# Expert gate one-hots: a quarter of the gated columns moved from the Vector engine to the Scalar engine, with the token-row schedule re-paced

A Trainium2 kernel in raw Bass, reviewed for correctness before it was run.

## The reference

~~~python
import jax, jax.numpy as jnp
from jax import lax
import numpy as np
D_MODEL = 1024
BATCH = 1
SEQ = 512
DEPTH = 1
DEC_BATCH = 8
DEC_SEQ = 4
PAST_LEN = 4096
PAGE_SIZE = 128
MIX_WIDTH = 2 * D_MODEL
SSD_WIDTH = MIX_WIDTH // 2
SSD_HEAD_DIM = 64
SSD_HEADS = SSD_WIDTH // SSD_HEAD_DIM
SSD_GROUPS = 2
SSD_STATE = 64
SSD_CHUNK = 128
SSD_CONV_DIM = SSD_WIDTH + 2 * SSD_GROUPS * SSD_STATE
LRU_WIDTH = MIX_WIDTH - SSD_WIDTH
LRU_BLOCKS = 16
LRU_BLOCK_DIM = LRU_WIDTH // LRU_BLOCKS
LRU_C = 8.0
CONV_W = 4
IN_PROJ_DIM = SSD_WIDTH + SSD_CONV_DIM + SSD_HEADS + 2 * LRU_WIDTH
PEER_HEADS = 8
PEER_KEYS = 128
PEER_EXPERTS = PEER_KEYS * PEER_KEYS
PEER_TOPK = 16
PEER_QDIM = 256
PEER_HALF = PEER_QDIM // 2
PEER_BLOCK = 256
PLE_DIM = 256
EPS = 1e-6
kernel_name = 'hymba_ssd_rglru_peer_step'
def rmsnorm(x, g):
    xf = x.astype(jnp.float32)
    out = xf * lax.rsqrt(jnp.mean(xf * xf, axis=-1, keepdims=True) + EPS)
    return (out * g.astype(jnp.float32)).astype(x.dtype)
def causal_conv(x, buf, w, b):
    L = x.shape[1]
    xp = jnp.concatenate([buf.astype(x.dtype), x], axis=1)
    y = b + xp[:, 0:L] * w[0]
    for k in range(1, CONV_W):
        y = y + xp[:, k:k + L] * w[k]
    return y, xp[:, -(CONV_W - 1):]
def segsum(x):
    T = x.shape[-1]
    cs = jnp.cumsum(x, axis=-1)
    diff = cs[..., :, None] - cs[..., None, :]
    mask = jnp.tril(jnp.ones((T, T), dtype=bool))
    return jnp.where(mask, diff, -jnp.inf)
def ssd_chunked(xs, dt, a, bm, cm, h0):
    b, l, H, P = xs.shape
    q = min(SSD_CHUNK, l)
    c = l // q
    rep = H // SSD_GROUPS
    bh = jnp.repeat(bm, rep, axis=2).reshape(b, c, q, H, SSD_STATE)
    ch = jnp.repeat(cm, rep, axis=2).reshape(b, c, q, H, SSD_STATE)
    xdt = (xs * dt[..., None]).reshape(b, c, q, H, P)
    da = (dt * a).reshape(b, c, q, H).transpose(0, 3, 1, 2)
    a_cs = jnp.cumsum(da, axis=-1)
    scores = jnp.einsum('bclhn,bcshn->bhcls', ch, bh) * jnp.exp(segsum(da))
    y_diag = jnp.einsum('bhcls,bcshp->bclhp', scores, xdt)
    decay_states = jnp.exp(a_cs[..., -1:] - a_cs)
    states = jnp.einsum('bclhn,bhcl,bclhp->bchpn', bh, decay_states, xdt)
    states = jnp.concatenate([h0.astype(states.dtype)[:, None], states], axis=1)
    chunk_decay = jnp.exp(segsum(jnp.pad(a_cs[..., -1], ((0, 0), (0, 0), (1, 0)))))
    new_states = jnp.einsum('bhzc,bchpn->bzhpn', chunk_decay, states)
    prev_states, final = new_states[:, :-1], new_states[:, -1]
    y_off = jnp.einsum('bclhn,bchpn,bhcl->bclhp', ch, prev_states, jnp.exp(a_cs))
    return (y_diag + y_off).reshape(b, l, H, P), final
def lru_scan(a_t, bx, h0):
    bx = bx.at[:, 0].add(a_t[:, 0] * h0.astype(bx.dtype))
    def comb(c1, c2):
        a1, b1 = c1
        a2, b2 = c2
        return a1 * a2, a2 * b1 + b2
    _, hs = lax.associative_scan(comb, (a_t, bx), axis=1)
    return hs, hs[:, -1]
def peer(xn, wq, sub_keys, expert_u, expert_v):
    B_, L_, D = xn.shape
    t = xn.reshape(-1, D)
    T = t.shape[0]
    nb = -(-T // PEER_BLOCK)
    t = jnp.pad(t, ((0, nb * PEER_BLOCK - T), (0, 0))).reshape(nb, PEER_BLOCK, D)
    def block(tb):
        n = tb.shape[0]
        qv = (tb @ wq).reshape(n, PEER_HEADS, 2, PEER_HALF)
        s = jnp.einsum('thcd,hckd->thck', qv, sub_keys).astype(jnp.float32)
        s_top, i_top = lax.top_k(s, PEER_TOPK)
        cand = (s_top[:, :, 0, :, None] + s_top[:, :, 1, None, :]).reshape(n, PEER_HEADS, -1)
        cand_idx = (i_top[:, :, 0, :, None] * PEER_KEYS + i_top[:, :, 1, None, :]).reshape(n, PEER_HEADS, -1)
        best, pos = lax.top_k(cand, PEER_TOPK)
        idx = jnp.take_along_axis(cand_idx, pos, axis=-1)
        g = jax.nn.softmax(best, axis=-1).astype(tb.dtype)
        u = expert_u[idx]
        act = jax.nn.gelu(jnp.einsum('td,thkd->thk', tb, u))
        v = expert_v[idx]
        return jnp.einsum('thk,thkd->td', g * act, v)
    out = lax.map(block, t).reshape(-1, D)[:T]
    return out.reshape(B_, L_, D)
def layer(h, p, ssd_h0, ssd_buf, lru_h0, lru_buf, lw):
    b, l, _ = h.shape
    xn = rmsnorm(h, lw['norm_mix'])
    proj = xn @ lw['w_in']
    s1 = SSD_WIDTH
    s2 = s1 + SSD_CONV_DIM
    s3 = s2 + SSD_HEADS
    s4 = s3 + LRU_WIDTH
    z, xbc, dt, gate, xl = jnp.split(proj, [s1, s2, s3, s4], axis=-1)
    xbc, ssd_buf_new = causal_conv(xbc, ssd_buf, lw['conv_ssd_w'], lw['conv_ssd_b'])
    xbc = jax.nn.silu(xbc)
    xs, bm, cm = jnp.split(xbc, [SSD_WIDTH, SSD_WIDTH + SSD_GROUPS * SSD_STATE], axis=-1)
    xs = xs.reshape(b, l, SSD_HEADS, SSD_HEAD_DIM)
    bm = bm.reshape(b, l, SSD_GROUPS, SSD_STATE)
    cm = cm.reshape(b, l, SSD_GROUPS, SSD_STATE)
    dt = jax.nn.softplus(dt + lw['dt_bias'])
    a = -jnp.exp(lw['a_log'])
    y, ssd_h = ssd_chunked(xs, dt, a, bm, cm, ssd_h0)
    y = y + lw['d_skip'][:, None] * xs
    y_ssd = rmsnorm(y.reshape(b, l, SSD_WIDTH) * jax.nn.silu(z), lw['norm_ssd'])
    xl, lru_buf_new = causal_conv(xl, lru_buf, lw['conv_lru_w'], lw['conv_lru_b'])
    xb = xl.reshape(b, l, LRU_BLOCKS, LRU_BLOCK_DIM)
    r_gate = jax.nn.sigmoid(jnp.einsum('blki,kij->blkj', xb, lw['w_rgate']).reshape(b, l, LRU_WIDTH) + lw['b_rgate'])
    i_gate = jax.nn.sigmoid(jnp.einsum('blki,kij->blkj', xb, lw['w_igate']).reshape(b, l, LRU_WIDTH) + lw['b_igate'])
    log_a = -LRU_C * r_gate * jax.nn.softplus(-lw['lru_lambda'])
    a_t = jnp.exp(log_a)
    mult = jnp.sqrt(-jnp.expm1(2.0 * log_a))
    hs, lru_h = lru_scan(a_t, mult * (i_gate * xl), lru_h0)
    y_lru = rmsnorm(hs * jax.nn.gelu(gate), lw['norm_lru'])
    h = h + jnp.concatenate([y_ssd, y_lru], axis=-1) @ lw['w_out']
    h = h + peer(rmsnorm(h, lw['norm_ffn']), lw['peer_wq'], lw['peer_keys'], lw['peer_u'], lw['peer_v'])
    g = jax.nn.sigmoid(rmsnorm(h, lw['norm_ple_gate']) @ lw['w_ple_gate'])
    h = h + rmsnorm((p @ lw['w_ple_proj']) * g, lw['norm_ple_out'])
    return h, ssd_h, ssd_buf_new, lru_h, lru_buf_new
def setup_inputs(seed: int = 0) -> dict:
    key = jax.random.key(seed)
    ks = jax.random.split(key, 40)
    f32 = jnp.float32
    def nrm(k, shape, scale):
        return jax.random.normal(k, shape, f32) * scale
    def gain(k, shape):
        return 1.0 + 0.02 * jax.random.normal(k, shape, f32)
    u_dt = jax.random.uniform(ks[0], (DEPTH, SSD_HEADS), f32)
    dt0 = jnp.exp(u_dt * (np.log(0.1) - np.log(0.001)) + np.log(0.001))
    dt_bias = dt0 + jnp.log(-jnp.expm1(-dt0))
    a_log = jnp.log(jax.random.uniform(ks[1], (DEPTH, SSD_HEADS), f32, minval=1.0, maxval=16.0))
    u_lam = jax.random.uniform(ks[2], (DEPTH, LRU_WIDTH), f32, minval=0.9, maxval=0.999)
    a_base = u_lam ** (1.0 / LRU_C)
    lru_lambda = jnp.log(a_base) - jnp.log1p(-a_base)
    return {
        'x_prompt': nrm(ks[3], (BATCH, SEQ, D_MODEL), 1.0),
        'x_sample': nrm(ks[4], (DEC_BATCH, DEC_SEQ, D_MODEL), 1.0),
        'state_ssd': nrm(ks[5], (DEPTH, DEC_BATCH, SSD_HEADS, SSD_HEAD_DIM, SSD_STATE), 0.5),
        'state_ssd_conv': nrm(ks[6], (DEPTH, DEC_BATCH, CONV_W - 1, SSD_CONV_DIM), 1.0),
        'state_lru': nrm(ks[7], (DEPTH, DEC_BATCH, LRU_WIDTH), 0.5),
        'state_lru_conv': nrm(ks[8], (DEPTH, DEC_BATCH, CONV_W - 1, LRU_WIDTH), 1.0),
        'p_prompt': nrm(ks[9], (DEPTH, BATCH, SEQ, PLE_DIM), 1.0),
        'p_sample': nrm(ks[10], (DEPTH, DEC_BATCH, DEC_SEQ, PLE_DIM), 1.0),
        'norm_mix': gain(ks[11], (DEPTH, D_MODEL)),
        'w_in': nrm(ks[12], (DEPTH, D_MODEL, IN_PROJ_DIM), D_MODEL ** -0.5),
        'conv_ssd_w': nrm(ks[13], (DEPTH, CONV_W, SSD_CONV_DIM), CONV_W ** -0.5),
        'conv_ssd_b': nrm(ks[14], (DEPTH, SSD_CONV_DIM), 0.02),
        'dt_bias': dt_bias,
        'a_log': a_log,
        'd_skip': gain(ks[15], (DEPTH, SSD_HEADS)),
        'norm_ssd': gain(ks[16], (DEPTH, SSD_WIDTH)),
        'conv_lru_w': nrm(ks[17], (DEPTH, CONV_W, LRU_WIDTH), CONV_W ** -0.5),
        'conv_lru_b': nrm(ks[18], (DEPTH, LRU_WIDTH), 0.02),
        'w_rgate': nrm(ks[19], (DEPTH, LRU_BLOCKS, LRU_BLOCK_DIM, LRU_BLOCK_DIM), LRU_BLOCK_DIM ** -0.5),
        'b_rgate': nrm(ks[20], (DEPTH, LRU_WIDTH), 0.02),
        'w_igate': nrm(ks[21], (DEPTH, LRU_BLOCKS, LRU_BLOCK_DIM, LRU_BLOCK_DIM), LRU_BLOCK_DIM ** -0.5),
        'b_igate': nrm(ks[22], (DEPTH, LRU_WIDTH), 0.02),
        'lru_lambda': lru_lambda,
        'norm_lru': gain(ks[23], (DEPTH, LRU_WIDTH)),
        'w_out': nrm(ks[24], (DEPTH, MIX_WIDTH, D_MODEL), MIX_WIDTH ** -0.5),
        'norm_ffn': gain(ks[25], (DEPTH, D_MODEL)),
        'peer_wq': nrm(ks[26], (DEPTH, D_MODEL, PEER_HEADS * PEER_QDIM), D_MODEL ** -0.5),
        'peer_keys': nrm(ks[27], (DEPTH, PEER_HEADS, 2, PEER_KEYS, PEER_HALF), PEER_HALF ** -0.5),
        'peer_u': nrm(ks[28], (DEPTH, PEER_EXPERTS, D_MODEL), D_MODEL ** -0.5),
        'peer_v': nrm(ks[29], (DEPTH, PEER_EXPERTS, D_MODEL), PEER_HEADS ** -0.5),
        'norm_ple_gate': gain(ks[30], (DEPTH, D_MODEL)),
        'w_ple_gate': nrm(ks[31], (DEPTH, D_MODEL, D_MODEL), D_MODEL ** -0.5),
        'w_ple_proj': nrm(ks[32], (DEPTH, PLE_DIM, D_MODEL), PLE_DIM ** -0.5),
        'norm_ple_out': gain(ks[33], (DEPTH, D_MODEL)),
        'norm_final': gain(ks[34], (D_MODEL,)),
    }
def reference(x_prompt, x_sample, state_ssd, state_ssd_conv, state_lru, state_lru_conv,
              p_prompt, p_sample, norm_mix, w_in, conv_ssd_w, conv_ssd_b, dt_bias, a_log,
              d_skip, norm_ssd, conv_lru_w, conv_lru_b, w_rgate, b_rgate, w_igate, b_igate,
              lru_lambda, norm_lru, w_out, norm_ffn, peer_wq, peer_keys, peer_u, peer_v,
              norm_ple_gate, w_ple_gate, w_ple_proj, norm_ple_out, norm_final):
    hp, hs = x_prompt, x_sample
    dt_ = x_prompt.dtype
    sp_ssd, sp_sconv, sp_lru, sp_lconv = [], [], [], []
    ss_ssd, ss_sconv, ss_lru, ss_lconv = [], [], [], []
    for i in range(DEPTH):
        lw = {
            'norm_mix': norm_mix[i], 'w_in': w_in[i],
            'conv_ssd_w': conv_ssd_w[i], 'conv_ssd_b': conv_ssd_b[i],
            'dt_bias': dt_bias[i], 'a_log': a_log[i], 'd_skip': d_skip[i], 'norm_ssd': norm_ssd[i],
            'conv_lru_w': conv_lru_w[i], 'conv_lru_b': conv_lru_b[i],
            'w_rgate': w_rgate[i], 'b_rgate': b_rgate[i], 'w_igate': w_igate[i], 'b_igate': b_igate[i],
            'lru_lambda': lru_lambda[i], 'norm_lru': norm_lru[i], 'w_out': w_out[i],
            'norm_ffn': norm_ffn[i], 'peer_wq': peer_wq[i], 'peer_keys': peer_keys[i],
            'peer_u': peer_u[i], 'peer_v': peer_v[i],
            'norm_ple_gate': norm_ple_gate[i], 'w_ple_gate': w_ple_gate[i],
            'w_ple_proj': w_ple_proj[i], 'norm_ple_out': norm_ple_out[i],
        }
        bp = hp.shape[0]
        hp, a1, a2, a3, a4 = layer(
            hp, p_prompt[i],
            jnp.zeros((bp, SSD_HEADS, SSD_HEAD_DIM, SSD_STATE), dt_),
            jnp.zeros((bp, CONV_W - 1, SSD_CONV_DIM), dt_),
            jnp.zeros((bp, LRU_WIDTH), dt_),
            jnp.zeros((bp, CONV_W - 1, LRU_WIDTH), dt_),
            lw)
        sp_ssd.append(a1); sp_sconv.append(a2); sp_lru.append(a3); sp_lconv.append(a4)
        hs, b1, b2, b3, b4 = layer(hs, p_sample[i], state_ssd[i], state_ssd_conv[i],
                                   state_lru[i], state_lru_conv[i], lw)
        ss_ssd.append(b1); ss_sconv.append(b2); ss_lru.append(b3); ss_lconv.append(b4)
    y_prompt = rmsnorm(hp, norm_final)
    y_sample = rmsnorm(hs, norm_final)
    ssd_state_p = jnp.stack(sp_ssd)
    ssd_conv_p = jnp.stack(sp_sconv)
    lru_state_p = jnp.stack(sp_lru)
    lru_conv_p = jnp.stack(sp_lconv)
    ssd_state_s = jnp.stack(ss_ssd)
    ssd_conv_s = jnp.stack(ss_sconv)
    lru_state_s = jnp.stack(ss_lru)
    lru_conv_s = jnp.stack(ss_lconv)
    return (y_prompt, y_sample, ssd_state_p, ssd_conv_p, lru_state_p, lru_conv_p,
            ssd_state_s, ssd_conv_s, lru_state_s, lru_conv_s)
_drawn_inputs = setup_inputs
def setup_inputs(seed=0):
    import zlib
    import numpy as np
    out = dict(_drawn_inputs(seed))
    spreads = {}
    factors = {'d_skip': 30.441,
     'norm_ssd': 11.352,
     'b_rgate': 8.0,
     'b_igate': 7.396,
     'norm_lru': 11.089,
     'norm_ffn': 10.41,
     'norm_ple_gate': 26.217,
     'norm_ple_out': 18.374,
     'norm_final': 8.122}
    for name, (base, spread) in spreads.items():
        noise = np.random.default_rng([zlib.crc32(name.encode()), seed]).standard_normal(out[name].shape)
        drawn = base * np.exp(spread * noise) if base else spread * noise
        out[name] = __import__('jax').numpy.asarray(drawn.astype(out[name].dtype))
    for name, factor in factors.items():
        out[name] = (out[name] * factor).astype(out[name].dtype)
    return out
~~~

## The kernel before

This version passed the check below.

Parts that the change does not touch are left out, as marked.

~~~python
import concourse.bass as bass
from concourse import mybir
from contextlib import ExitStack
F32 = mybir.dt.float32
F32R = mybir.dt.float32r
BF16 = mybir.dt.bfloat16
U32 = mybir.dt.uint32
ALU = mybir.AluOpType
ACT = mybir.ActivationFunctionType
AX = mybir.AxisListType
ds = bass.ds
P = 128
D = 1024
ND = D // P
NP = 512
NB, LB = 8, 4
T = NP + NB * LB
HT = T // 2
CW = 4
NH, HD, NS, NG = 16, 64, 64, 2
HG = NH // NG
NC = NP // P
NXS = (D + 2 * NG * NS) // P
NXC = NXS + ND
PADP = CW - 1 + NP
PADT = PADP + NB * (CW - 1 + LB)
NCV = PADT - (CW - 1)
EPS = 1e-6
PH, PK, TK = 8, 128, 16
NDB = NC
DT = NP - P
NIT = 2 * PH + PK
HEAD_AT = [0, 6, 12, 18, 34, 40, 46, 52]
LOOK = [29, 63]
QITEM = [n + 2 * s for n in HEAD_AT for s in range(2)]
UITEM = [m for m in range(NIT) if m not in QITEM]
GTK = 32
NGB = DT // GTK
NU = DT // 4
NCD = 80
GCOL = NDB * 64 + TK
IDC = 160
XL0, GA0, ZZ0, XB0, OL0, OS0 = 1, 9, 17, 25, 35, 43
NW = OS0 + ND
XBT = [8, 9] + list(range(ND))
RING_AT = 4 * 512 + 2 * 4 * D + 2 * 4 * ND * T
KP = 256 // P
NEG = -1e30
COLS = {}
# ... lines 50 to 55 left out
NCOL = _at
def halves(ap):
    return ap.rearrange("p (h n) -> p h n", h=2)
def plan(nc, start, *specs):
    r = []
    for name, shape, dt in specs:
# ... lines 62 to 68 left out
class Shared:
    def __init__(self, nc, ctx):
        self.nc, self.ctx, self.named = nc, ctx, {}
        base = (nc.sbuf_base + 63) // 64 * 64
        (self.h, self.ident, self.ones, self.par, self.epsc), self.free = plan(
            nc, base, ("h", [P, ND, T], F32), ("ident", [P, P], F32), ("ones", [P, P], F32),
            ("par", [P, NCOL], F32), ("epsc", [P, 1], F32))
        self.free = (self.free + 63) // 64 * 64
        self.PS = ctx.enter_context(nc.psum_tensor("PS", [P, 8, 512], F32))
    def sem(self, name):
        if name not in self.named:
            self.named[name] = self.ctx.enter_context(self.nc.semaphore(name))
# ... lines 81 to 86 left out
    def norm_act(self, a, r, src, sq, rstd, ready=None, more=0):
        S = self.sem
        for k in range(ND):
            if r * ND + k >= 2:
                a.wait_ge(S("sq_free"), r * ND + k - 1)
            if ready:
                a.wait_ge(S(ready), more + k + 1)
            a.activation(sq[:, k % 2, :], src[:, k, :], ACT.Square).then_inc(S("sq_ready"), 1)
        a.wait_ge(S("sq_free"), (r + 1) * ND)
        if r >= 1:
            a.wait_ge(S("normed"), r * ND)
        a.activation(halves(rstd[:, :]), self.pair(3), ACT.Sqrt, scale=1.0 / D, bias=self.epsc[:, 0:1]
                     ).then_inc(S("root"), 1)
    def norm_pe(self, pe, r, sq):
        S = self.sem
# ... lines 102 to 107 left out
    def norm_dve(self, v, r, src, dst, g, rstd):
        S = self.sem
# ... lines 110 to 115 left out
class Ring:
    def __init__(self, nc, sh, uw, vn, start):
        self.S, self.uw, self.vn = sh.sem, uw, vn
        (self.Rw, self.Rh, self.Rl), self.end = plan(
            nc, start, ("Rw", [P, 4, D], F32), ("Rh", [P, 4, D], F32R), ("Rl", [P, 4, D], F32R))
    def load(self, sp, m):
# ... lines 122 to 138 left out
def mixer(nc, sh, ring, x, wm, par, head, w_rg, w_ig, conv_in, s0, lru0, ssd_p, ssd_s, conv_o, lru_o):
    S, PS, pair, col = sh.sem, sh.PS, sh.pair, sh.col
    h, ident, ones, epsc, par_sb = sh.h, sh.ident, sh.ones, sh.epsc, sh.par
    SL = ND * T * 4
    def at(name, offset, shape, dt=F32):
        return nc.alloc_sbuf_tensor_at(name, shape, dt, offset=offset)
    def after(offset, size):
        return offset + (size + 63) // 64 * 64
    (xl, gg, sq, cin, cout, mask, mask2, TM, nacm, lv, lo_), A2 = plan(
        nc, sh.free, ("xl", [P, ND, T], F32), ("gg", [P, ND, T], F32), ("sq", [P, 2, T], F32),
        ("cin", [P, NXC, NB, CW - 1], F32), ("cout", [P, NXC, 27], F32), ("mask", [P, P], F32),
# ... lines 150 to 153 left out
    AT = A2 + 2 * SL
    A3 = AT + 2 * SL
    (Wr, Whi, Wlo), A4 = plan(nc, A3, ("Wr", [P, 2, ND, P], F32), ("Whi", [P, 2, ND, P], F32R),
                              ("Wlo", [P, 2, ND, P], F32R))
    A5 = A4 + SL
    A6 = A5 + NXS * T * 4
    A7 = after(A6, 4 * PADT * 4)
    (Btok, rstd, AZ, l0, lt, spl, hv, segm, smS, eS, selJ, gmask, dec), end = plan(
        nc, A7, ("Btok", [P, NC, P], F32), ("rstd", [P, T], F32), ("AZ", [NH, 3, 2, 32], F32),
        ("l0", [P, ND, NB], F32), ("lt", [P, 4, NB], F32), ("spl", [P, 2, ND], F32), ("hv", [NH, 4], F32),
# ... lines 164 to 183 left out
    ctmp = at("ctmp", A6 + (2 * PADT * 4 + 31) // 32 * 32, [P, 2, PADT])
    (XZ, CZ, BZ, Ls, xdS, yoS, t1, CBs, CBm), _ = plan(
        nc, AT, ("XZ", [P, ND, 64], F32), ("CZ", [P, NB * 64 + 64], F32), ("BZ", [P, 64], F32),
        ("Ls", [64, HG, 32], F32), ("xdS", [64, HG * HD], F32), ("yoS", [64, HG * HD], F32),
        ("t1", [P, ND, 32], F32), ("CBs", [64, 32], F32), ("CBm", [P, NC, NG, P], F32))
    LA = AT + 14976
    assert _ <= LA, _ - AT
    L = [at("L0", LA, [P, NH, P]), at("L1", LA + 8192, [P, NH, P]),
         at("L2", A2, [P, NH, P]), at("L3", A2 + 8192, [P, NH, P])]
    s0s = at("s0s", LA, [P, HG, NB, HD])
    (xwS, ces), _ = plan(nc, LA + 16384, ("xwS", [64, HG * HD], F32), ("ces", [P, HG, 32], F32))
    assert _ <= A3, _ - A3
    (xdt, xw, ST, stt, BTb), _ = plan(
        nc, A2 + 16384, ("xdt", [P, NH * HD], F32), ("xw", [P, NH * HD], F32), ("ST", [P, 2, HG * HD], F32),
        ("stt", [P, HG * HD], F32), ("BTb", [64, NB, P], F32))
# ... lines 199 to 206 left out
    acsd = nc.dram_tensor("acsd", [NC, NH, P], F32, kind="Internal").ap()
    eacd = nc.dram_tensor("eacd", [NC, NH, P], F32, kind="Internal").ap()
    acss = nc.dram_tensor("acss", [NH, 32], F32, kind="Internal").ap()
    eacss = nc.dram_tensor("eacss", [NH, 32], F32, kind="Internal").ap()
# ... lines 211 to 561 left out
    def scalar(a):
# ... lines 563 to 568 left out
        def conv_in_(i, n):
# ... lines 570 to 583 left out
            if i >= 2:
                a.wait_ge(S("act_c"), 2 * (i - 1))
            a.activation(ctmp[:, s, 0:NCV], xpad[:, s, 0:NCV], ACT.Identity, scale=col("conv_w", chan(i)),
                         bias=col("conv_b", chan(i))).then_inc(S("cv0"), 1)
        def conv_out(i):
            s = i % 2
# ... lines 590 to 598 left out
        def sigmoids(m):
            a.wait_ge(S("rg_mm"), m + 1)
            a.activation(halves(rg[:, m, :]), pair(2), ACT.Sigmoid, bias=col("b_r", m)).then_inc(S("sig"), 1)
            a.activation(halves(ig[:, m, :]), pair(3), ACT.Sigmoid, bias=col("b_i", m)).then_inc(S("sig"), 1)
        def decays(m):
            q = m % 4
            a.wait_ge(S("sig"), 2 * (m + 1))
            if m >= 4:
                a.wait_ge(S("scan"), m - 3)
            a.activation(av[:, q, :], rg[:, m, :], ACT.Exp, scale=spl[:, 0, m:m + 1]).then_inc(S("lav"), 1)
        def tanhs(m):
            a.wait_ge(S("sig"), 2 * (m + 1))
            if m >= 4:
                a.wait_ge(S("scan"), m - 3)
            a.activation(th[:, m % 4, :], rg[:, m, :], ACT.Tanh, scale=spl[:, 1, m:m + 1]).then_inc(S("lth"), 1)
        def root(m):
            a.wait_ge(S("l1ma"), 2 * (m + 1))
            a.activation(th[:, m % 4, :], th[:, m % 4, :], ACT.Sqrt).then_inc(S("lroot"), 1)
        def square(r, k, dst, src):
            a.activation(dst, src, ACT.Square).then_inc(S("sq_ready"), 1)
        def norm_root(r, dst):
            a.wait_ge(S("sq_free"), (r + 1) * ND)
            a.activation(halves(dst), pair(3), ACT.Sqrt, scale=1.0 / D, bias=epsc[:, 0:1]).then_inc(S("root"), 1)
        def exps(c):
            a.wait_ge(S("lmin"), c + 1)
            for hd in range(NH):
                m = a.activation(L[c][:, hd, :], L[c][:, hd, :], ACT.Exp, bias=nacm[:, c, hd:hd + 1])
            m.then_inc(S("lexp"), 1)
        a.preload_act_table(ACT.Sqrt)
# ... lines 628 to 639 left out
        for n in range(1, NW + 1):
# ... lines 641 to 659 left out
            if n == 2:
# ... lines 661 to 664 left out
                a.wait_ge(S("spa"), 2)
                a.activation(dtw[:, 0, :], dtw[:, 0, :], ACT.Exp, scale=-1.0).then_inc(S("spa"), 1)
                a.activation(lv[:, 0, :], lv[:, 0, :], ACT.Exp, scale=-1.0).then_inc(S("spa"), 1)
                a.activation(hv[:, 2:3], hv[:, 1:2], ACT.Exp).then_inc(S("spa"), 1)
            if n == 4:
# ... lines 670 to 699 left out
            if n == 19:
# ... lines 701 to 707 left out
                a.copy(smS[:, :, :], PS[0:64, 5, 0:3 * HG].rearrange("p (q j) -> p q j", q=3)).then_inc(S("tmv"), 1)
                a.mul(nacm[:, :, :], PS[:, 4, 0:NC * NH].rearrange("p (c h) -> p c h", c=NC), -1.0
                      ).then_inc(S("tmv"), 1)
                a.wait_ge(S("tmv"), 2)
# ... lines 712 to 752 left out
            if n == 41:
                a.wait_ge(S("ymm"), NC)
                a.wait_ge(S("yg"), 2 * NC)
                for k in range(ND):
                    a.mul(yh[:, k, 0:NP], xs[:, k, 0:NP], col("norm_ssd", k)).then_inc(S("shl"), 1)
                    a.activation(sq8[:, k, 0:NP], xs[:, k, 0:NP], ACT.Square).then_inc(S("shl"), 1)
            if n == 42:
                a.wait_ge(S("sad"), 5)
                for k in range(ND):
                    a.mul(yh[:, k, NP:T], xs[:, k, NP:T], col("norm_ssd", k)).then_inc(S("shl"), 1)
                a.activation(sq8[:, :, NP:T], xs[:, 0:ND, NP:T], ACT.Square).then_inc(S("sq_ready"), ND)
            if n == 44:
                a.preload_act_table(ACT.Sqrt)
# ... lines 766 to 1125 left out
            if n == NW - 1:
                for m in range(3):
                    ring.lo(v, m)
        ring.lo(v, 3)
    return sync, pool, tensor, scalar, vector
def experts(nc, sh, ring, keys, vn, un):
    S, PS, pair, h, ident = sh.sem, sh.PS, sh.pair, sh.h, sh.ident
    def after_mixer(e):
        for name, n in (("mm", NW), ("ose", 2 * ND), ("out_s", 16 * 3), ("sp_out", 16), ("root", 4)):
            e.wait_ge(S(name), n)
    (gd, dots, coef, idxU, xtok, Xh, Xl), R0 = plan(
        nc, sh.free, ("gd", [P, IDC], F32), ("dots", [P, IDC], F32), ("coef", [P, IDC], F32), ("idxU", [P, IDC], U32),
        ("xtok", [P, D], F32), ("Xh", [P, ND, T], F32R), ("Xl", [P, ND, T], F32R))
    assert R0 <= sh.free + RING_AT
    Rh, Rl = ring.Rh, ring.Rl
    (Ab, ug, yacc, yaccS, xtokS, fold), R0 = plan(
        nc, ring.end, ("Ab", [P, 4, DT], F32), ("ug", [P, 4, D], F32), ("yacc", [P, D], F32), ("yaccS", [P, D], F32),
        ("xtokS", [P, D], F32), ("fold", [P, 32], F32))
    (rstd, qT, kT, tk, tkS, tr, cand, crep, m16, i16, b16, p16), R1 = plan(
        nc, R0, ("rstd_f", [P, T], F32),
        ("qT", [P, 2, T], F32), ("kT", [P, 2 * PH, PK], F32), ("tk", [P, 2, NDB, 2, PK], F32),
        ("tkS", [P, 2, 2, PK], F32), ("tr", [P, NDB + 1, 2, PK], F32), ("cand", [P, NDB + 1, NCD], F32),
        ("crep", [P, NDB + 1, NCD], F32), ("m16", [P, NDB + 1, 2, TK], F32), ("i16", [P, NDB + 1, 2, TK], U32),
        ("b16", [P, NDB + 1, TK], F32), ("p16", [P, NDB + 1, TK], U32))
    (xf,), R2 = plan(nc, R1, ("xf", [P, ND, T], F32))
    (pos, best, itop, itopS, E, tu_u, tu, ab, ij0, gm), e_ = plan(
        nc, R1, ("pos", [P, GCOL], U32), ("best", [P, GCOL], F32), ("itop", [P, NDB, 2, TK, 4], BF16),
        ("itopS", [P, 2, TK], BF16), ("E", [P, 2, TK, 64], BF16), ("tu_u", [P, 2, GCOL], U32),
        ("tu", [P, 5, GCOL], F32), ("ab", [P, 2, GCOL], BF16), ("ij0", [P, 2, 80], F32), ("gm", [P, 2, 17], F32))
    (gs, ijg, iota, iotaX), _ = plan(
        nc, max(R2, e_), ("gs", [P, NDB - 1, 3, P], F32), ("ijg", [P, 3, DT], F32), ("iota", [P, PK], F32),
        ("iotaX", [P, TK, 64], BF16))
    (Aoh, Boh, stg), g_ = plan(
        nc, R0, ("Aoh", [P, 4, 4, PK], F32), ("Boh", [P, 2, 8, PK], F32), ("stg", [P, 2, PK, GTK], F32))
    assert g_ <= max(R2, e_)
    (Aq, Gq0, Hh, Hl), _ = plan(
        nc, R0, ("Aq", [P, 3, 4, DT], F32), ("Gq0", [P, NGB, 8 * GTK], F32),
        ("Hh", [P, 2, 4, DT], F32R), ("Hl", [P, 2, 4, DT], F32R))
    Gq = [Gq0, nc.alloc_sbuf_tensor_at("Gq1", [P, NGB, 8 * GTK], F32, offset=sh.free + 4 * 640 + 4 * D + 4 * ND * T)]
    gates = nc.dram_tensor("gates", [NGB, P, PK, GTK], F32, kind="Internal").ap()
    acts = nc.dram_tensor("acts", [PK, P, DT], F32, kind="Internal").ap()
    VI = NIT
    NALL = NIT + PK
    TURN = 77
    G0 = 79
    GEND = 139
    def need(e, name, v):
        if v > 0:
            e.wait_ge(S(name), v)
    def u_of(m):
        return UITEM.index(m) if m in UITEM else None
    def head_at(n, at):
        return HEAD_AT.index(n - at) if n - at in HEAD_AT else None
    def units_upto(n):
        return min(NU, max(0, (NU * (n - G0 + 1) + GEND - G0) // (GEND - G0 + 1)))
    def units(n):
        return range(units_upto(n - 1), units_upto(n))
    ROWS = [(46, 0), (78, 36), (VI - 1, 120), (NALL - 5, 2 * IDC)]
    def rows_upto(n):
        for (n0, r0), (n1, r1) in zip(ROWS, ROWS[1:]):
            if n <= n1:
                return r0 + max(0, n - n0) * (r1 - r0) // (n1 - n0)
        return 2 * IDC
    def rows(n):
        return range(rows_upto(n - 1), rows_upto(n))
    def sync(sp):
        after_mixer(sp)
        sp.dma_start(kT[:, :, :], keys).then_inc(S("keys_in"), 16)
        def store_act(u):
            sp.wait_ge(S("glu"), u + 1)
            sp.dma_start(acts[u, :, :], Ab[:, u % 4, :]).then_inc(S("as%d" % (u % 4)), 16)
        def store_gates(b):
            sp.wait_ge(S("gev"), 8 * (b + 1))
            sp.dma_start(gates[b, :, :, :], stg[:, b % 2, :, :]).then_inc(S("gw%d" % (b % 2)), 16)
        def load_a(i):
            need(sp, "hlo", i - 2)
            for s in range(4):
                sp.wait_ge(S("as%d" % s), 16 * (i + 1))
            sp.dma_start(Aq[:, i % 3, :, :], acts[4 * i:4 * i + 4, :, :].rearrange("i p t -> p i t")
                         ).then_inc(S("aq%d" % (i % 3)), 16)
        def load_g(o):
            need(sp, "hfd", 2 * o - 2)
            sp.dma_start(Gq[o % 2][:, :, :], gates[:, :, 8 * o:8 * o + 8, :].rearrange("b p i t -> p b (i t)")
                         ).then_inc(S("gq%d" % (o % 2)), 16)
        for m in range(4, NALL + 8):
            n = m - 8
            if n >= 0 and u_of(n) is not None:
                store_act(u_of(n))
            for j in units(n):
                if j % 8 == 7:
                    store_gates(j // 8)
            if m == NIT + 6:
                sp.wait_ge(S("wmm"), NIT)
                load_g(1)
            if m < NALL:
                ring.load(sp, m)
            if n == GEND:
# ... lines 1223 to 1225 left out
                for i in range(3):
                    load_a(i)
            g = m - 7 - VI
            if g >= -2 and g % 4 == 2 and g // 4 + 4 < PK // 4:
                i = g // 4 + 4
                if i % 2 == 0:
                    load_g(i // 2)
                load_a(i)
    def pool(p):
        after_mixer(p)
        p.iota(iotaX[:, :, :], [[1, TK], [0, 64]], base=0, channel_multiplier=0, allow_small_or_imprecise_dtypes=True
               ).then_inc(S("cst"), 1)
        p.iota(iota[:, :], [[1, PK]], base=0, channel_multiplier=0, allow_small_or_imprecise_dtypes=True
               ).then_inc(S("cst"), 1)
        p.memset(yacc[:, :], 0.0).then_inc(S("cst"), 1)
        p.memset(yaccS[:, :], 0.0).then_inc(S("cst"), 1)
        p.wait_ge(S("cst"), 4)
        for r in range(2 * IDC):
            if r % 80 == 0 and r < IDC:
                p.wait_ge(S("idx"), r // 80 + 1)
            need(p, "sdt", r - 3)
            p.indirect_dma_start(out=ug[:, r % 4, :], out_offset=None, in_=un if r < IDC else vn,
                                 in_offset=bass.IndirectOffsetOnAxis(ap=idxU[:, r % IDC:r % IDC + 1], axis=0)
                                 ).then_inc(S("gt%d" % (r % 4)), 16)
    def tensor(pe):
        pe.wait_ge(S("s0d"), 1 + NB)
        pe.wait_ge(S("keys_in"), 16)
        def q_item(m, i):
            q = m % 4
            pe.wait_ge(S("rlo"), m + 1)
            need(pe, "qev", i)
            for k in range(ND):
                if i == 0:
# ... lines 1259 to 1266 left out
        def u_item(m, g):
            q = m % 4
            pe.wait_ge(S("rlo"), m + 1)
            need(pe, "glu", g - 1)
            out = PS[:, g % 2, 0:DT]
            for k in range(ND):
                w = slice(k * P, (k + 1) * P)
# ... lines 1274 to 1277 left out
        def v_item(m):
            q, g = m % 4, m - VI
            pe.wait_ge(S("rlo"), m + 1)
            pe.wait_ge(S("hlo"), g // 4 + 1)
            hh, hl = Hh[:, (g // 4) % 2, g % 4, :], Hl[:, (g // 4) % 2, g % 4, :]
            for d in range(ND):
# ... lines 1284 to 1286 left out
                pe.matmul(out, Rh[:, q, w], hl, start=False, stop=False)
                r = pe.matmul(out, Rl[:, q, w], hh, start=False, stop=(g == PK - 1))
                if g == PK - 1:
                    pe.transpose(PS[:, d, 0:P], yacc[:, w], ident[:, :]).then_inc(S("fin"), 1)
            r.then_inc(S("wmm"), 1)
        def token_rows():
            pe.wait_ge(S("root"), 4)
            pe.wait_ge(S("x4"), 1)
            for k in range(ND):
                m = pe.transpose(PS[:, 4 + k // 4, (k % 4) * P:(k % 4 + 1) * P], xf[:, k, 0:P], ident[:, :])
            m.then_inc(S("xt"), 1)
            for k in range(ND):
                m = pe.transpose(PS[:, 6 + k // 4, (k % 4) * P:(k % 4 + 1) * P], ug[:, 0, k * P:(k + 1) * P],
                                 ident[:, :])
            m.then_inc(S("xt"), 1)
        def scores(hd):
            pe.wait_ge(S("qev"), 2 * hd + 2)
            if hd == 0:
                pe.wait_ge(S("xtc"), 4)
            need(pe, "tkc", 4 * hd)
            q = hd % 4
            for s in range(2):
                for b in range(NDB):
                    m = pe.matmul(PS[:, 4 + 2 * s, b * PK:(b + 1) * PK],
                                  qT[:, s, b * P:(b + 1) * P], kT[:, 2 * hd + s, :], start=True, stop=True)
                m = pe.matmul(PS[32 * q:32 * q + 32, 5 + 2 * s, 0:PK], qT[:, s, NP:T], kT[:, 2 * hd + s, :],
                              start=True, stop=True)
                m.then_inc(S("scm"), 1)
        def turns():
            pe.wait_ge(S("sx"), 2)
            for b in range(NDB - 1):
                for q in range(3):
                    m = pe.transpose(PS[:, 4 + b, q * P:(q + 1) * P], gs[:, b, q, :], ident[:, :])
                m.then_inc(S("gtp"), 1)
        def gate_unit(j):
            pe.wait_ge(S("ga"), j + 1)
            pe.wait_ge(S("gb"), j // 2 + 1)
            need(pe, "gev", j - 1)
            for u in range(4):
                t = 4 * (j % 2) + u
                out = PS[:, 2 + j % 2, u * PK:(u + 1) * PK]
                m = pe.matmul(out, Boh[:, (j // 2) % 2, t, :], Aoh[:, j % 4, u, :], start=True, stop=True)
            m.then_inc(S("gmm"), 1)
        for n in range(NIT):
            if u_of(n) is None:
                q_item(n, QITEM.index(n))
            else:
                u_item(n, u_of(n))
            if n == 1:
                token_rows()
            if head_at(n, 3) is not None:
                scores(head_at(n, 3))
            if n == TURN:
                turns()
            for j in units(n):
                gate_unit(j)
        pe.wait_ge(S("glu"), PK)
        pe.wait_ge(S("gev"), NU)
        for n in range(NIT, NALL):
            if n == NALL - 1:
                pe.wait_ge(S("sdt"), 2 * IDC)
            v_item(n)
        pe.wait_ge(S("add"), 1)
        for k in range(ND):
            m = pe.matmul(PS[:, 0, 32 * k:32 * k + 32], yaccS[:, k * P:(k + 1) * P], fold[:, :], start=True, stop=True)
        m.then_inc(S("fin"), 1)
    def scalar(a):
        a.wait_ge(S("sq_free"), 4 * ND)
        a.activation(halves(rstd[:, :]), pair(3), ACT.Sqrt, scale=1.0 / D, bias=sh.epsc[:, 0:1]).then_inc(S("root"), 1)
        a.preload_act_table(ACT.Gelu_apprx_tanh)
        def q_out(n, i):
            a.wait_ge(S("wmm"), n + 1)
            need(a, "scm", i - 1)
            a.copy(halves(qT[:, i % 2, :]), pair(1)).then_inc(S("qev"), 1)
        def u_out(n, g):
            a.wait_ge(S("wmm"), n + 1)
            need(a, "as%d" % (g % 4), 16 * (g // 4))
            a.activation(Ab[:, g % 4, :], PS[:, g % 2, 0:DT], ACT.Gelu_apprx_tanh).then_inc(S("glu"), 1)
        def score_out(hd):
            q, r = hd // 4, slice(32 * (hd % 4), 32 * (hd % 4) + 32)
            for s in range(2):
                a.wait_ge(S("scm"), 2 * hd + s + 1)
                need(a, "tkd", hd - 1)
                a.copy(tk[:, hd % 2, :, s, :], PS[:, 4 + 2 * s, :].rearrange("p (b k) -> p b k", b=NDB)
                       ).then_inc(S("tkc"), 1)
                a.copy(tkS[r, q, s, :], PS[r, 5 + 2 * s, 0:PK]).then_inc(S("tkc"), 1)
        def turn_out(b):
            a.wait_ge(S("gtp"), b + 1)
            a.copy(ijg[:, :, b * P:(b + 1) * P], PS[:, 4 + b, 0:3 * P].rearrange("p (q t) -> p q t", q=3)
                   ).then_inc(S("gtc"), 1)
        def gate_out(j):
            b = j // 8
            a.wait_ge(S("gmm"), j + 1)
            if j % 8 == 0 and b >= 2:
                a.wait_ge(S("gw%d" % (b % 2)), 16 * (b // 2))
            a.copy(stg[:, b % 2, :, 4 * (j % 8):4 * (j % 8) + 4].rearrange("p i t -> p t i"),
                   PS[:, 2 + j % 2, :].rearrange("p (t i) -> p t i", t=4)).then_inc(S("gev"), 1)
        def h_hi(i):
            a.wait_ge(S("hfd"), i + 1)
            need(a, "wmm", VI + 4 * (i - 1) if i >= 2 else 0)
            a.copy(Hh[:, i % 2, :, :], Aq[:, i % 3, :, :]).then_inc(S("hhi"), 1)
        def exps(g):
            a.preload_act_table(ACT.Exp)
            a.wait_ge(S("smx"), g + 1)
            a.activation(tu[:, 4, :], tu[:, 4, :], ACT.Exp).then_inc(S("cf"), 1)
            a.preload_act_table(ACT.Gelu_apprx_tanh)
        for k in range(ND):
            a.wait_ge(S("normed"), 3 * ND + k + 1)
            a.copy(Xh[:, k, :], xf[:, k, :]).then_inc(S("xs"), 1)
        a.wait_ge(S("out_s"), 16 * 3)
        for n in range(NIT):
            if u_of(n) is None:
                q_out(n, QITEM.index(n))
            else:
                u_out(n, u_of(n))
            ring.hi(a, n + 4)
            if n == 1:
                for s, dst in enumerate((xtok, xtokS)):
                    a.wait_ge(S("xt"), s + 1)
                    for q in range(2):
                        a.copy(dst[:, q * 512:(q + 1) * 512], PS[:, 4 + 2 * s + q, :]).then_inc(S("xtc"), 1)
            if head_at(n, 4) is not None:
                score_out(head_at(n, 4))
            if n in (LOOK[0] + 1, LOOK[1] + 1):
                exps(LOOK.index(n - 1))
            if n == TURN + 1:
                for b in range(NDB - 1):
                    turn_out(b)
            for j in units(n):
                gate_out(j)
            if n == NIT - 1:
                h_hi(0)
        for n in range(NIT, NALL):
            if n + 4 < NALL:
                ring.hi(a, n + 4)
            g = n - VI
            if g % 4 == 1 and g // 4 + 1 < PK // 4:
                h_hi(g // 4 + 1)
            if rows_upto(n) >= IDC > rows_upto(n - 1):
                a.wait_ge(S("sdt"), IDC)
                a.activation(coef[:, :], dots[:, :], ACT.Gelu_apprx_tanh).then_inc(S("cf"), 1)
    def vector(v):
        v.wait_ge(S("root"), 4)
        v.reciprocal(rstd[:, :], rstd[:, :]).then_inc(S("rst"), 1)
        v.wait_ge(S("rst"), 4)
        def x_lo(k):
            v.wait_ge(S("xs"), k + 1)
            v.tensor_tensor(Xl[:, k, :], xf[:, k, :], Xh[:, k, :].bitcast(F32), ALU.subtract).then_inc(S("xl"), 1)
        for k in range(ND):
            v.scalar_tensor_tensor(out=xf[:, k, :], in0=h[:, k, :], scalar=sh.col("norm_ffn", k), in1=rstd[:, :],
                                   op0=ALU.mult, op1=ALU.mult).then_inc(S("normed"), 1)
            if k >= 1:
                x_lo(k - 1)
        x_lo(ND - 1)
        tc = S("tc")
        LOW = -3.0e38
        ntc = [0]
        def one():
            ntc[0] += 1
            return 1
        def topk(hd, part):
# ... lines 1448 to 1534 left out
        def lookup(g, b):
# ... lines 1536 to 1545 left out
            else:
                e = E[:, :, :, 0:TK]
                v.tensor_tensor(e, ab[:, :, NDB * 64:].unsqueeze(2).broadcast_to([P, 2, TK, TK]),
                                    iotaX[:, :, 0:TK].unsqueeze(1).broadcast_to([P, 2, TK, TK]), ALU.is_equal).then_inc(tc, one())
                v.wait_ge(tc, ntc[0])
                v.tensor_tensor(e, e, itopS[:, :, :].unsqueeze(3).broadcast_to([P, 2, TK, TK]), ALU.mult).then_inc(tc, one())
                v.wait_ge(tc, ntc[0])
                tree(e, ij0[:, :, 64:80])
                v.wait_ge(tc, ntc[0])
                v.scalar_tensor_tensor(out=idxU[:, 80 * g:80 * g + 80], in0=ij0[:, 0, :], scalar=float(PK),
                                           in1=ij0[:, 1, :], op0=ALU.mult, op1=ALU.add).then_inc(tc, one())
        def softmax(g):
            v.wait_ge(S("cf"), g + 1)
            sm = tu[:, 4, :]
            v.tensor_reduce(gm[:, 0, 0:16].rearrange("p (b h) -> p b h", b=NDB),
                                std(sm).rearrange("p b k h -> p b h k"), AX.X, ALU.add).then_inc(tc, one())
            v.tensor_reduce(gm[:, 0, 16:17], sm[:, NDB * 64:], AX.X, ALU.add).then_inc(tc, one())
            v.wait_ge(tc, ntc[0])
            v.reciprocal(gm[:, 1, :], gm[:, 0, :]).then_inc(tc, one())
            v.wait_ge(tc, ntc[0])
            rc = gm[:, 1, 0:16].rearrange("p (b h) -> p b h", b=NDB).unsqueeze(2).broadcast_to([P, NDB, TK, 4])
            v.tensor_tensor(gs[:, :, 2, 64 * g:64 * g + 64].rearrange("p b (k h) -> p b k h", h=4),
                                std(sm)[:, 1:, :, :], rc[:, 1:, :, :], ALU.mult).then_inc(tc, one())
            v.tensor_tensor(gd[:, 80 * g:80 * g + 64].rearrange("p (k h) -> p k h", h=4),
                                sm[:, 0:64].rearrange("p (k h) -> p k h", h=4),
                                gm[:, 1, 0:4].unsqueeze(1).broadcast_to([P, TK, 4]), ALU.mult).then_inc(tc, one())
            v.tensor_scalar(gd[:, 80 * g + 64:80 * g + 80], sm[:, NDB * 64:], gm[:, 1, 16:17], None, ALU.mult).then_inc(tc, one())
            v.wait_ge(tc, ntc[0])
            v.sem_inc(S("idx"), 1)
            v.sem_inc(S("sx"), 1)
        def one_hot_a(j):
            need(v, "gmm", j - 3)
            for u in range(4):
                t = 4 * j + u
                m = v.tensor_scalar(Aoh[:, j % 4, u, :], iota[:, :], ijg[:, 0, t:t + 1],
                                    ijg[:, 2, t:t + 1], ALU.is_equal, ALU.mult)
            m.then_inc(S("ga"), 1)
        def one_hot_b(j):
            need(v, "gmm", 2 * j - 2)
            v.tensor_tensor(Boh[:, j % 2, :, :], iota[:, :].unsqueeze(1).broadcast_to([P, 8, PK]),
                            ijg[:, 1, 8 * j:8 * j + 8].unsqueeze(2).broadcast_to([P, 8, PK]),
                            ALU.is_equal).then_inc(S("gb"), 1)
        def h_full(i):
            v.wait_ge(S("aq%d" % (i % 3)), 16 * (i // 3 + 1))
            v.wait_ge(S("gq%d" % ((i // 2) % 2)), 16 * (i // 4 + 1))
            v.tensor_tensor(Aq[:, i % 3, :, :].rearrange("p i (b t) -> p i b t", b=NGB),
                            Aq[:, i % 3, :, :].rearrange("p i (b t) -> p i b t", b=NGB),
                            Gq[(i // 2) % 2][:, :, (i % 2) * 4 * GTK:(i % 2 + 1) * 4 * GTK]
                            .rearrange("p b (i t) -> p i b t", i=4), ALU.mult).then_inc(S("hfd"), 1)
        def h_lo(i):
            v.wait_ge(S("hhi"), i + 1)
            v.tensor_tensor(Hl[:, i % 2, :, :], Aq[:, i % 3, :, :], Hh[:, i % 2, :, :].bitcast(F32), ALU.subtract
                            ).then_inc(S("hlo"), 1)
        def row(r):
            q, c = r % 4, r % IDC
            own = c % 80 < 64
            v.wait_ge(S("gt%d" % q), 16 * (r // 4 + 1))
            if r < IDC:
                v.tensor_tensor_reduce(ug[:, q, :], ug[:, q, :], (xtok if own else xtokS)[:, :], 1.0, 0.0, ALU.mult,
                                       ALU.add, dots[:, c:c + 1]).then_inc(S("sdt"), 1)
            else:
                y = yacc if own else yaccS
                v.wait_ge(S("sdt"), r)
                v.scalar_tensor_tensor(out=y[:, :], in0=ug[:, q, :], scalar=coef[:, c:c + 1],
                                       in1=y[:, :], op0=ALU.mult, op1=ALU.add).then_inc(S("sdt"), 1)
        v.wait_ge(S("cst"), 4)
        for n in range(NALL):
            if n + 4 < NALL:
                ring.lo(v, n + 4)
            for part in range(6):
# ... lines 1616 to 1635 left out
            if n == 4:
                v.wait_ge(S("xtc"), 4)
            for j in units(n + 2):
                if j % 32 == 0:
                    v.wait_ge(S("gtc"), j // 32 + 1)
                if j % 2 == 0:
                    one_hot_b(j // 2)
                one_hot_a(j)
            g = n - VI
            if n == NIT - 2:
                h_full(0)
            if n == NIT - 1:
                h_lo(0)
            if g >= 0 and g % 4 == 0 and g // 4 + 1 < PK // 4:
                h_full(g // 4 + 1)
            if g >= 0 and g % 4 == 2 and g // 4 + 1 < PK // 4:
                h_lo(g // 4 + 1)
            for r in rows(n):
                if r == IDC:
                    v.wait_ge(S("cf"), 3)
                    v.tensor_tensor(coef[:, :], coef[:, :], gd[:, :], ALU.mult).then_inc(S("cf"), 1)
# ... lines 1657 to 1665 left out
def closing(nc, sh, pT, w_ple, y):
    S, pair, h = sh.sem, sh.pair, sh.h
    (hn, mv, pe_in, W, gbuf, sq, rstd), end = plan(
        nc, sh.free, ("hn", [P, ND, T], F32), ("mv", [P, ND, T], F32), ("pe_in", [P, KP, T], F32),
        ("w_ple_ring", [P, 2, ND + KP, P], F32), ("gbuf", [P, 2, T], F32), ("sq_c", [P, 2, T], F32),
        ("rstd_c", [P, T], F32))
    (xhi, xlo, Whi, Wlo), _ = plan(
        nc, end, ("chi", [P, ND + KP, T], F32R), ("clo", [P, ND + KP, T], F32R),
        ("w_ple_hi", [P, 2, ND + KP, P], F32R), ("w_ple_lo", [P, 2, ND + KP, P], F32R))
    def need(e, name, i, by, k):
        e.wait_ge(S(name), k if i is None else i * by + k)
    def split_hi(a, i, s, n):
        need(a, "wp%d" % s, i, 16, 16 * (n // 2 + 1))
        if n >= 2:
            need(a, "plm", i, 2, n - 1)
        a.copy(Whi[:, s, :, :], W[:, s, :, :]).then_inc(S("cwhi"), 1)
    def split_lo(v, i, s, n):
        need(v, "cwhi", i, 2, n + 1)
        v.tensor_tensor(Wlo[:, s, :, :], W[:, s, :, :], Whi[:, s, :, :].bitcast(F32), ALU.subtract
                        ).then_inc(S("cwlo"), 1)
# ... lines 1686 to 1723 left out
    def scalar(a):
# ... lines 1725 to 1736 left out
        def gate(i, s, n):
            need(a, "plm", i, 2, n + 1)
            need(a, "plp", i, 2, n + 1)
            a.activation(halves(gbuf[:, s, :]), pair(s), ACT.Sigmoid).then_inc(S("plg"), 1)
        with a.Fori(0, ND // 2 - 1) as i:
# ... lines 1742 to 1748 left out
    def vector(v):
# ... lines 1750 to 1758 left out
        def gated(i, s, n):
            need(v, "plg", i, 2, n + 3)
            dst = halves(mv[:, n, :]) if i is None else \
                mv[:, ds(i * 2 + n, 1), :].rearrange("p a (h n) -> p (a h) n", h=2)
# ... lines 1763 to 1803 left out
def layout(i):
# ... lines 1805 to 1836 left out
    d["lru0"] = np.ascontiguousarray(g["state_lru"][0].reshape(NB, ND, P).transpose(2, 1, 0))
    d["keys"] = np.ascontiguousarray(g["peer_keys"][0].reshape(2 * PH, PK, P).transpose(2, 0, 1))
    u = g["peer_u"][0]
    uw = np.empty((NIT, P, ND, P), np.float32)
    uw[QITEM] = tiles(g["peer_wq"][0])
    uw[UITEM] = u.reshape(PK, PK, ND, P).transpose(0, 3, 2, 1)
    d["uw"] = uw
    d["un"], d["vn"] = u, g["peer_v"][0]
# ... lines 1845 to 1848 left out
OUTS = {"y": (P, ND, T), "ssd_p": (P, HG * HD), "ssd_s": (P, HG, NB, HD), "conv_o": (P, NXC, 27),
        "lru_o": (P, ND, 1 + NB)}
def kernel(**inputs):
# ... lines 1852 to 1856 left out
    args = {n: nc.dram_tensor(n, a.shape, mybir.dt.from_np(a.dtype), kind="ExternalInput").ap() for n, a in d.items()}
    args |= {n: nc.dram_tensor(n, s, F32, kind="ExternalOutput").ap() for n, s in OUTS.items()}
# ... lines 1859 to 1872 left out
~~~

## The change

The gate matrices are built from one-hot columns, and the Vector engine builds all four gated columns of each unit. This version gives the fourth column to the Scalar engine: it squares the distance between `iota` and the key index, then applies `Relu` with scale -2·gate and bias gate, which leaves the gate at the matching key and zero elsewhere. A new tile `ijn` holds the gates times -2, and `Asq` holds the squared distances in two slots. The Vector time saved is used to run more gathered rows before the second expert phase, by raising the `ROWS` point at `VI - 1` from 120 to 146.

~~~diff
--- before.py
+++ after.py
@@ -1154,10 +1154,10 @@
         ("tu", [P, 5, GCOL], F32), ("ab", [P, 2, GCOL], BF16), ("ij0", [P, 2, 80], F32), ("gm", [P, 2, 17], F32))
     (gs, ijg, iota, iotaX), _ = plan(
         nc, max(R2, e_), ("gs", [P, NDB - 1, 3, P], F32), ("ijg", [P, 3, DT], F32), ("iota", [P, PK], F32),
         ("iotaX", [P, TK, 64], BF16))
-    (Aoh, Boh, stg), g_ = plan(
-        nc, R0, ("Aoh", [P, 4, 4, PK], F32), ("Boh", [P, 2, 8, PK], F32), ("stg", [P, 2, PK, GTK], F32))
+    (Aoh, Boh, stg, Asq, ijn), g_ = plan(
+        nc, R0, ("Aoh", [P, 4, 4, PK], F32), ("Boh", [P, 2, 8, PK], F32), ("stg", [P, 2, PK, GTK], F32), ("Asq", [P, 2, PK], F32), ("ijn", [P, DT], F32))
     assert g_ <= max(R2, e_)
     (Aq, Gq0, Hh, Hl), _ = plan(
         nc, R0, ("Aq", [P, 3, 4, DT], F32), ("Gq0", [P, NGB, 8 * GTK], F32),
         ("Hh", [P, 2, 4, DT], F32R), ("Hl", [P, 2, 4, DT], F32R))
@@ -1179,9 +1179,9 @@
     def units_upto(n):
         return min(NU, max(0, (NU * (n - G0 + 1) + GEND - G0) // (GEND - G0 + 1)))
     def units(n):
         return range(units_upto(n - 1), units_upto(n))
-    ROWS = [(46, 0), (78, 36), (VI - 1, 120), (NALL - 5, 2 * IDC)]
+    ROWS = [(46, 0), (78, 36), (VI - 1, 146), (NALL - 5, 2 * IDC)]
     def rows_upto(n):
         for (n0, r0), (n1, r1) in zip(ROWS, ROWS[1:]):
             if n <= n1:
                 return r0 + max(0, n - n0) * (r1 - r0) // (n1 - n0)
@@ -1319,8 +1319,9 @@
                     m = pe.transpose(PS[:, 4 + b, q * P:(q + 1) * P], gs[:, b, q, :], ident[:, :])
                 m.then_inc(S("gtp"), 1)
         def gate_unit(j):
             pe.wait_ge(S("ga"), j + 1)
+            pe.wait_ge(S("gaa"), 2 * j + 2)
             pe.wait_ge(S("gb"), j // 2 + 1)
             need(pe, "gev", j - 1)
             for u in range(4):
                 t = 4 * (j % 2) + u
@@ -1373,8 +1374,19 @@
         def turn_out(b):
             a.wait_ge(S("gtp"), b + 1)
             a.copy(ijg[:, :, b * P:(b + 1) * P], PS[:, 4 + b, 0:3 * P].rearrange("p (q t) -> p q t", q=3)
                    ).then_inc(S("gtc"), 1)
+            a.mul(ijn[:, b * P:(b + 1) * P], PS[:, 4 + b, 2 * P:3 * P], -2.0).then_inc(S("gtn"), 1)
+        def one_hot_act(j):
+            t = 4 * j + 3
+            a.wait_ge(S("gtc"), t // P + 1)
+            a.wait_ge(S("gtn"), t // P + 1)
+            need(a, "gmm", j - 3)
+            a.activation(Asq[:, j % 2, :], iota[:, :], ACT.Square, scale=-1.0, bias=ijg[:, 0, t:t + 1]
+                         ).then_inc(S("gaa"), 1)
+            a.wait_ge(S("gaa"), 2 * j + 1)
+            a.activation(Aoh[:, j % 4, 3, :], Asq[:, j % 2, :], ACT.Relu, scale=ijn[:, t:t + 1],
+                         bias=ijg[:, 2, t:t + 1]).then_inc(S("gaa"), 1)
         def gate_out(j):
             b = j // 8
             a.wait_ge(S("gmm"), j + 1)
             if j % 8 == 0 and b >= 2:
@@ -1411,8 +1423,10 @@
                 exps(LOOK.index(n - 1))
             if n == TURN + 1:
                 for b in range(NDB - 1):
                     turn_out(b)
+            for j in units(n + 2):
+                one_hot_act(j)
             for j in units(n):
                 gate_out(j)
             if n == NIT - 1:
                 h_hi(0)
@@ -1574,9 +1588,9 @@
             v.sem_inc(S("idx"), 1)
             v.sem_inc(S("sx"), 1)
         def one_hot_a(j):
             need(v, "gmm", j - 3)
-            for u in range(4):
+            for u in range(3):
                 t = 4 * j + u
                 m = v.tensor_scalar(Aoh[:, j % 4, u, :], iota[:, :], ijg[:, 0, t:t + 1],
                                     ijg[:, 2, t:t + 1], ALU.is_equal, ALU.mult)
             m.then_inc(S("ga"), 1)
~~~

## The check

The check is the build for the chip, then a run in the instruction-level simulator with its race detector on. The run must end, and the outputs must be finite and agree with the reference within bounds. The ways it can end:

A. it passes
B. a data race: two accesses to the same memory (SBUF, PSUM or DRAM) that nothing orders, a PSUM bank conflict among them
C. a semaphore race: a wait that different increments can meet, or an increment or clear that is not ordered with a wait and can change what the wait sees
D. deadlock or hang: instructions wait on each other for ever, whether the build finds the cycle, the simulator stops, or the run times out
E. NaN or inf turns up in an output or on the way
F. wrong values: finite, but they differ from the reference by more than the check allows
G. a read of memory that was never written or still holds another tile's data, or an access out of bounds
H. the build refuses the kernel: no space, an operand or instruction that the hardware rules do not allow, or a check of the builder such as low-precision accumulation
I. the chip stops the program with an error

## The review, before the run

**Scalar program order (least trusted).** The new loop `for j in units(n + 2): one_hot_act(j)` runs two trips ahead of `gate_out`. With NU = 96, G0 = 79 and GEND = 139:
- `units_upto(78)` = (0 + 60)//61 = 0.
- `units_upto(79)` = (96 + 60)//61 = 2.
- So `units(79)` is {0, 1}, and the Scalar engine reaches `one_hot_act(0)` at n = 77.

Its first wait there is `a.wait_ge(S("gtc"), t // P + 1)` with t = 3, so `gtc` must be at least 1. The only visible increment of `gtc` is in `turn_out`. That also runs on the Scalar engine, under `if n == TURN + 1`, at n = 78. At n = 77 that branch is false, so the wait precedes its own producer in one in-order instruction stream. The following `gtn` wait has the same shape.

The Vector engine uses the same `units(n + 2)` lead and also waits on `gtc` at n = 77. That was sound because another engine did the increment. The lead was copied to the engine that produces the data.

The stall spreads:
- Vector stops at n = 77 on `gtc` ≥ 1.
- Tensor finishes `turns()`, but soon needs `glu` values that Scalar no longer produces. `gate_unit(0)` would also wait for `ga` 1 and `gaa` 2.
- Sync stops on `glu` or the ring.

Nothing outside Scalar can raise `gtc`. Running `turn_out` at n = TURN, before the one-hot loop, or giving Scalar a lead of one trip would remove the cycle.

**Other counts.** `gaa` rises twice per unit, and `wait_ge(S("gaa"), 2 * j + 1)` and `2 * j + 2` match that. `ga` is still incremented once per unit, on the third column. Only Scalar increments `gaa` and `gtn`, so no foreign increment can meet a wait.

**Slot reuse.** `Aoh[:, j % 4, 3, :]` is rewritten after `need(a, "gmm", j - 3)`, which means unit j-4 has been consumed. `Asq` has two slots. The square of unit j follows the `Relu` of unit j-2, and the intervening wait on `gaa` ≥ 2j-1 covers that `Relu`'s completion.

**Space and aliasing.** `Aoh`, `Boh` and `stg` take 49152 B. `Asq` adds 1024 and `ijn` 1536, giving 51712 B. R2 lies 35200 + 17408 = 52608 B past R0, so the assert holds.

By the plan's sizes, `Asq` lies over `tu[:, 4, :]` and `ijn` over `ab` and part of `ij0`. Those are last used in lookup and softmax. `softmax` waits on `tc` before it raises `sx`, `turns()` waits for `sx` ≥ 2, and `turn_out` waits for `gtp`. The reuse is ordered.

**Row schedule.** With 146 at n = 143, rows reach 160 at n = 153 (146 + 10·174//124 = 160, from 158 at n = 152). Scalar computes `coef` at n = 153 after `sdt` ≥ 160. Vector needs `cf` ≥ 3 for row 160 at n = 154, so no cycle arises. Row 80 falls at n = 104, after the second index batch.

**Numerics.** The squared distance is an exact integer. At the match the result is g; elsewhere g - 2g·d² ≤ -g, which `Relu` turns into 0. Softmax gates are non-negative. The Trainium skill's "ScalarE: Activation LUTs" says cheap functions such as relu appear in every table set, and that scale and bias may be per-partition pointers.

**PSUM.** The extra `a.mul` in `turn_out` reads the same bank as the copy before it, on the same engine. It adds no new pair of engines. The later gate matmuls use banks 2 and 3, while these reads are in banks 4 to 6.

Chances: A 2%, B 2%, C 1%, D 91%, E 0.5%, F 1%, G 0.5%, H 1.5%, I 0.5%.
Forecast: D.

## The result

The version deadlocked.

~~~text
DeadlockException: Deadlock detected!
simulate(): machine quiescent with 17 timeline(s) still parked — deadlock:
  core 0 I-16087: parked on SemWait { wait: SyncWait { sync_type: semaphore, id: 231, ant_name: Some("gtc"), wait_mode: sem_ge_imm, wait_value: Some(1), wait_reg: None }, receive_overhead_ns: 4 }
  core 0 I-19715: parked on SemWait { wait: SyncWait { sync_type: semaphore, id: 231, ant_name: Some("gtc"), wait_mode: sem_ge_imm, wait_value: Some(1), wait_reg: None }, receive_overhead_ns: 7 }
  core 0 I-19716: parked on DeviceAcquire { device: Engine { engine: DVE, component: WAIT_STAGE }, role: OTHER, parts: DeviceParts { mask: 65535, mode: 0 } }
  core 0 I-19717: parked on DeviceAcquire { device: Engine { engine: DVE, component: WAIT_STAGE }, role: OTHER, parts: DeviceParts { mask: 65535, mode: 0 } }
  core 0 I-19718: parked on DeviceAcquire { device: Engine { engine: DVE, component: WAIT_STAGE }, role: OTHER, parts: DeviceParts { mask: 65535, mode: 0 } }
  core 0 I-19719: parked on DeviceAcquire { device: Engine { engine: DVE, component: WAIT_STAGE }, role: OTHER, parts: DeviceParts { mask: 65535, mode: 0 } }
  core 0 I-19720: parked on DeviceAcquire { device: Engine { engine: DVE, component: WAIT_STAGE }, role: OTHER, parts: DeviceParts { mask: 65535, mode: 0 } }
  core 0 I-19721: parked on DeviceAcquire { device: Engine { engine: DVE, component: WAIT_STAGE }, role: OTHER, parts: DeviceParts { mask: 65535, mode: 0 } }
  core 0 I-19723: parked on DeviceAcquire { device: Engine { engine: DVE, component: WAIT_STAGE }, role: OTHER, parts: DeviceParts { mask: 65535, mode: 0 } }
  core 0 I-19725: parked on DeviceAcquire { device: Engine { engine: DVE, component: WAIT_STAGE }, role: OTHER, parts: DeviceParts { mask: 65535, mode: 0 } }
  core 0 I-19728: parked on DeviceAcquire { device: Engine { engine: DVE, component: ISSUE_QUEUE }, role: OTHER, parts: DeviceParts { mask: 65535, mode: 0 } }
  core 0 I-2005: parked on SemWait { wait: SyncWait { sync_type: semaphore, id: 169, ant_name: Some("sdt"), wait_mode: sem_ge_imm, wait_value: Some(34), wait_reg: None }, receive_overhead_ns: 8 }
  core 0 I-727: parked on SemWait { wait: SyncWait { sync_type: semaphore, id: 135, ant_name: Some("glu"), wait_mode: sem_ge_imm, wait_value: Some(63), wait_reg: None }, receive_overhead_ns: 0 }
  core 0 I-8771: parked on SemWait { wait: SyncWait { sync_type: semaphore, id: 203, ant_name: Some("ga"), wait_mode: sem_ge_imm, wait_value: Some(1), wait_reg: None }, receive_overhead_ns: 12 }
  Core 0: AC
~~~

## The repair

A later version passed the same check. Against the failing version:

~~~diff
--- before.py
+++ after.py
@@ -1418,19 +1418,19 @@
                     for q in range(2):
                         a.copy(dst[:, q * 512:(q + 1) * 512], PS[:, 4 + 2 * s + q, :]).then_inc(S("xtc"), 1)
             if head_at(n, 4) is not None:
                 score_out(head_at(n, 4))
             if n in (LOOK[0] + 1, LOOK[1] + 1):
                 exps(LOOK.index(n - 1))
             if n == TURN + 1:
                 for b in range(NDB - 1):
                     turn_out(b)
-            for j in units(n + 2):
+            for j in units(n + 1):
                 one_hot_act(j)
             for j in units(n):
                 gate_out(j)
             if n == NIT - 1:
                 h_hi(0)
         for n in range(NIT, NALL):
             if n + 4 < NALL:
                 ring.hi(a, n + 4)
             g = n - VI
~~~

## Why

**The fault.** In `scalar(a)`, two parts of the trip body over `n` matter. `turn_out(b)` runs under `if n == TURN + 1`, which is n = 78. Below it stands the new loop `for j in units(n + 2): one_hot_act(j)`.

With NU = 96, G0 = 79 and GEND = 139, `units_upto(78)` is 60 // 61 = 0 and `units_upto(79)` is 156 // 61 = 2. So `units(79)` is {0, 1}, and the Scalar engine reaches `one_hot_act(0)` at n = 77.

In Scalar's stream the waiter therefore comes first, at n = 77: `a.wait_ge(S("gtc"), t // P + 1)` with t = 3, a wait for 1. The holder comes later, at n = 78: the copy in `turn_out`, the only visible increment of `gtc`. Scalar waits for its own later instruction, and no other engine's printed code can release it.

**How the message follows.**
- Two instructions are parked on `gtc` ≥ 1. The waits on `gtc` are in `one_hot_act` on Scalar and in the Vector loop under `if j % 32 == 0`. The instructions numbered just after I-19715 are parked on DVE stages, so that one is probably the Vector wait.
- The wait for `ga` ≥ 1 is `gate_unit(0)` on Tensor at n = 79. Vector would have raised `ga` in `one_hot_a(0)`, which follows its `gtc` wait.
- The wait for `glu` ≥ 63 is `store_act(62)` on sync. All 16 entries of `QITEM` lie below 78, so item 78 has u = 62.
- The wait for `sdt` ≥ 34 is Pool's `need(p, "sdt", r - 3)` at r = 37. `rows_upto(76)` is 33 and `rows_upto(77)` is 34, so Vector stopped at n = 77 before row 33.

These values fix the trip for Scalar too. To reach `gate_unit(0)`, Tensor passed `u_item(79, 63)`, which needs `glu` ≥ 62, while sync still lacks the 63rd. So Scalar finished `u_out(77, 61)` and did not complete `u_out(78, 62)`.

**The repair.** One line changes: `for j in units(n + 1):`. At n = 77 `units(78)` is empty. At n = 78 the three `turn_out` calls come first and raise `gtc` and `gtn` to 3; `one_hot_act(0)` and `one_hot_act(1)` follow.

`turn_out` itself waits on `gtp`, which Tensor raises in `turns()` at its own trip 77, without needing the new one-hots. The waits on `gtc` and `gtn` stay, and their producer now precedes them. That is a cure and does not merely silence the check.

Vector keeps its lead of two. It still waits for `gtc` at its n = 77, but another engine raises it, as in the version before the change.

**Not involved.** The `ROWS` point at 146, the tiles `Asq` and `ijn`, the two `gaa` increments per unit, `range(3)` on Vector and the `Relu` arithmetic are unchanged by the repair, and the repaired version passed.

**Not settled.** The log is cut short, so not all 17 parked timelines are printed. The cost in time of the shorter Scalar lead is not shown. Keeping the lead of two and moving `turn_out` to n = TURN ahead of the one-hot loop might also serve; not run.

## On a chip

It would hang on a chip too: the Trainium skill's "PSUM — Partial Sum Buffer" says the ScalarE queue is strict FIFO, so the copy that raises `gtc` cannot overtake the wait in front of it. The printed code supplies no other increment of `gtc`, so the run would end in a timeout; no chip run is shown.

## The review in hindsight

The review was right. The deciding step was to work out `units(79)` = {0, 1}, place `one_hot_act(0)` at n = 77, and then ask which engine raises `gtc` and at which trip. It also saw why the same lead was sound on Vector, and it named the lead of one trip that the repair uses.

One detail of the spread was off. It wrote that Tensor "soon needs `glu` values that Scalar no longer produces", with the gate unit as a further wait. Tensor's waits at n = 78 and n = 79 ask for `glu` 61 and 62, and Scalar had already reached 62. Tensor therefore first stopped on `ga` ≥ 1 in `gate_unit(0)`. Carrying `need(pe, "glu", g - 1)` through with g = 63 would have shown this. The forecast did not depend on it. Outside the spread, the review put row 80 at n = 104; `rows(104)` is {78, 79}, so row 80 falls at n = 105, which changes nothing here.

## What to carry to other kernels

When work moves from one engine to another along with its look-ahead loop, list every wait in the moved code and find which engine raises each semaphore. If it is now the same engine, the increment must come earlier in that engine's stream, so compute the first trip of the waiter and the trip of the producer. A lead that was sound across two engines can become a wait on the engine's own later instruction. Check the first trip in which the loop is not empty, since here that single trip decided it.
